# A change to a kernel

A Trainium2 kernel in Tile. Each change is traced through the code before it is run; then its result is given, and at the end why.

## The inputs

From the reference program:

~~~python
D_MODEL = 1024
BATCH = 1
SEQ = 512
DEPTH = 1
DEC_BATCH = 1
DEC_SEQ = 512
PAST_LEN = 128
PLE_DIM = 256
M_HEADS = 4
M_QK = 128
M_V = 256
M_CHUNK = 64
M_CONV = 5
A_HEADS = 8
A_NOPE = 128
A_ROPE = 64
A_V = 128
Q_LORA = 256
KV_LORA = 256
ROPE_THETA = 10000.0
Q_BLOCK = 128
D_FF = -(-(8 * D_MODEL) // (3 * 256)) * 256
EPS = 1e-6
M_QK_W = 2 * M_HEADS * M_QK
M_V_W = M_HEADS * M_V
M_GATE_W = 4 * M_HEADS
MERGE_W = 2 * D_MODEL
IN_SIZES = (M_QK_W, M_V_W, M_V_W, M_GATE_W, Q_LORA, KV_LORA, A_ROPE, MERGE_W)
IN_W = M_QK_W + 2 * M_V_W + M_GATE_W + Q_LORA + KV_LORA + A_ROPE + MERGE_W
kernel_name = "hybrid_mlstm_mla_encoder"
_drawn_inputs = setup_inputs
def setup_inputs(seed: int = 0) -> dict:
    key = jax.random.key(seed)
    ks = jax.random.split(key, 32)
    def nrm(k, shape, scale):
        return jax.random.normal(k, shape, jnp.float32) * scale
    def gain(k, shape):
        return 1.0 + 0.05 * jax.random.normal(k, shape, jnp.float32)
    i_bias = nrm(ks[10], (DEPTH, 2 * M_HEADS), 0.1)
    f_bias = 3.0 + nrm(ks[11], (DEPTH, 2 * M_HEADS), 0.5)
    return {
        "x_prompt": nrm(ks[0], (BATCH, SEQ, D_MODEL), 1.0),
        "x_sample": nrm(ks[1], (DEC_BATCH, DEC_SEQ, D_MODEL), 1.0),
        "p_prompt": nrm(ks[2], (DEPTH, BATCH, SEQ, PLE_DIM), 1.0),
        "p_sample": nrm(ks[3], (DEPTH, DEC_BATCH, DEC_SEQ, PLE_DIM), 1.0),
        "g_mix": gain(ks[4], (DEPTH, D_MODEL)),
        "w_in": nrm(ks[5], (DEPTH, D_MODEL, IN_W), D_MODEL ** -0.5),
        "b_gate": jnp.concatenate([i_bias, f_bias], axis=-1),
        "conv_w": nrm(ks[6], (DEPTH, M_CONV, M_QK_W), M_CONV ** -0.5),
        "g_mhead": gain(ks[7], (DEPTH, M_V_W)),
        "w_mo": nrm(ks[8], (DEPTH, M_V_W, D_MODEL), M_V_W ** -0.5),
        "g_q": gain(ks[9], (DEPTH, Q_LORA)),
        "w_uq": nrm(ks[12], (DEPTH, Q_LORA, A_HEADS * (A_NOPE + A_ROPE)), Q_LORA ** -0.5),
        "g_kv": gain(ks[13], (DEPTH, KV_LORA)),
        "w_ukv": nrm(ks[14], (DEPTH, KV_LORA, A_HEADS * (A_NOPE + A_V)), KV_LORA ** -0.5),
        "w_ao": nrm(ks[15], (DEPTH, A_HEADS * A_V, D_MODEL), (A_HEADS * A_V) ** -0.5),
        "w_out": nrm(ks[16], (DEPTH, D_MODEL, D_MODEL), D_MODEL ** -0.5),
        "g_ffn": gain(ks[17], (DEPTH, D_MODEL)),
        "w_gate": nrm(ks[18], (DEPTH, D_MODEL, D_FF), D_MODEL ** -0.5),
        "w_up": nrm(ks[19], (DEPTH, D_MODEL, D_FF), D_MODEL ** -0.5),
        "w_down": nrm(ks[20], (DEPTH, D_FF, D_MODEL), D_FF ** -0.5),
        "w_ple": nrm(ks[21], (DEPTH, PLE_DIM, D_MODEL), PLE_DIM ** -0.5),
        "w_ple_gate": nrm(ks[22], (DEPTH, D_MODEL, D_MODEL), D_MODEL ** -0.5),
        "g_final": gain(ks[23], (D_MODEL,)),
    }
def setup_inputs(seed=0):
    import zlib
    import numpy as np
    out = dict(_drawn_inputs(seed))
    spreads = {}
    factors = {'g_mhead': 17.293, 'g_q': 8.0, 'g_kv': 8.0, 'g_ffn': 6.006}
    for name, (base, spread) in spreads.items():
        noise = np.random.default_rng([zlib.crc32(name.encode()), seed]).standard_normal(out[name].shape)
        drawn = base * np.exp(spread * noise) if base else spread * noise
        out[name] = __import__('jax').numpy.asarray(drawn.astype(out[name].dtype))
    for name, factor in factors.items():
        out[name] = (out[name] * factor).astype(out[name].dtype)
    return out
~~~

## The kernel

This version passes the check below. Parts that the changes do not touch are left out, as marked.

~~~python
from contextlib import ExitStack
import concourse.bass as bass
import concourse.tile as tile
from concourse import mybir
from concourse._compat import with_exitstack
F32 = mybir.dt.float32
F32R = mybir.dt.float32r
I32 = mybir.dt.int32
AF = mybir.ActivationFunctionType
ALU = mybir.AluOpType
PSUM = bass.MemoryType.PSUM
DRAM = bass.MemoryType.DRAM
P = 128
T = 512
NB = T // P
G = 2
D = 1024
KD = D // P
# ... lines 19 to 23 left out
NEG = -1.0e30
# ... lines 25 to 30 left out
NCOL = 80
W8 = {}
for _n in ["gate"]:
    W8[_n] = 0
for _h in range(MH):
    for _i, _n in enumerate(["q", "k", "v0", "v1", "o0", "o1"]):
        W8[f"{_n}{_h}" if len(_n) == 1 else f"{_n[0]}{2 * _h + int(_n[1])}"] = 1 + 6 * _h + _i
for _i in range(2):
    W8[f"cq{_i}"] = 25 + _i
    W8[f"ckv{_i}"] = 27 + _i
for _i in range(8):
    W8[f"gm{_i}"] = 29 + _i
    W8[f"ga{_i}"] = 37 + _i
    W8[f"mo{_i}"] = 45 + _i
    W8[f"ao{_i}"] = 53 + _i
    W8[f"out{_i}"] = 61 + _i
    W8[f"pg{_i}"] = 69 + _i
for _i in range(NF):
    W8[f"fg{_i}"] = 77 + _i
    W8[f"fu{_i}"] = 77 + NF + _i
NW8 = 77 + 2 * NF
FWD_OFF = [0, 4, 7, 9]
BWD_OFF = [0, 1, 3, 6]
@with_exitstack
def encoder_kernel(ctx: ExitStack, tc: tile.TileContext, a):
    nc = tc.nc
    pinned = [False]
    class Engine:
        def __init__(self, e):
# ... lines 60 to 72 stand in the diff
    ids = [0]
    def nm(s):
        ids[0] += 1
        return f"{s}_{ids[0]}"
    class Slots:
        def __init__(self, name, side=None, **bufs):
            self.ctx = ExitStack()
            self.pool = self.ctx.enter_context(tc.tile_pool(name=name, bufs=1, side=side, reuse_waits="tile"))
# ... lines 81 to 85 left out
    WP = Slots("WP", wst=2, whi=2, wlo=2)
    EV = Slots("EV", ch=2, bk=2)
# ... lines 88 to 94 left out
            t = self.tags[n]
            return self.pool.tile([P, T], F32, name=nm(n), tag=t, bufs=self.bufs[t])
    pb = [None]
    def banks(name, bufs, **tags):
        if pb[0]:
            pb[0].ctx.close()
        pb[0] = Banks(name, bufs, tags) if name else None
    def bank(n="mm"):
# ... lines 103 to 109 stand in the diff
        return cols[:, o : o + 1]
    one = cp.tile([P, 1], F32, name="one")
    GP.memset(one, 1.0)
    onesr = cp.tile([P, P], F32R, name="onesr")
    GP.tensor_copy(out=onesr, in_=one.to_broadcast([P, P]))
    ones = onesr.bitcast(F32)
    rcol = [cp.tile([P, 2 * NB], F32, name=f"rcol{g}") for g in range(G)]
    hg = cp.tile([P, 8], F32, name="hg")
    V.tensor_scalar(out=hg, in0=cols[:, 24:32], scalar1=0.5, scalar2=None, op0=ALU.mult)
    def lo_of(out, src, hi, e=V):
        e.tensor_tensor(out=out, in0=src, in1=hi.bitcast(F32), op=ALU.subtract)
    def split(src, sl, tag, n, e=V):
        hi = sl(tag, n + "h", F32R)
        S.copy(hi, src)
        lo = sl(tag, n + "l", F32R)
        lo_of(lo, src, hi, e)
        return hi, lo
# ... lines 127 to 133 stand in the diff
        lo_of(lo[:, :n], st[:, :n], hi[:, :n])
        return hi, lo
    last_mm = [None]
    def proj1(w, x, nk=KD, off=0, bn="mm", tok=slice(0, T), mid=None):
        whi, wlo = w
        bk = bank(bn)[:, tok]
        for k in range(nk):
            c = slice(off + k * P, off + (k + 1) * P)
            if mid and k == nk - 3:
                mid()
            hi, lo = (v[:, tok] for v in x[k])
            E.matmul(bk, whi[:, c], hi, start=k == 0, stop=False)
            E.matmul(bk, whi[:, c], lo, start=False, stop=False)
            last_mm[0] = E.matmul(bk, wlo[:, c], hi, start=False, stop=k == nk - 1)
        return bk
    def w8(name):
        return weight(a["w8"][W8[name]])
    def rsqrt(src, n, scale):
# ... lines 152 to 155 left out
        V.tensor_scalar(out=v, in0=src, scalar1=scale, scalar2=EPS, op0=ALU.mult, op1=ALU.add)
        sh = tl("ri", I32)
        V.tensor_scalar(out=sh, in0=v.bitcast(I32), scalar1=1, scalar2=None, op0=ALU.logical_shift_right)
        y0 = tl("ry", I32) if w == 8 else sh
        V.tensor_scalar(out=y0, in0=sh, scalar1=-1, scalar2=MAGIC, op0=ALU.mult, op1=ALU.add)
        y = y0.bitcast(F32)
        t = tl("rt")
        V.tensor_tensor(out=t, in0=y, in1=y, op=ALU.mult)
        V.tensor_tensor(out=t, in0=t, in1=v, op=ALU.mult)
        t2 = tl("ru")
        V.scalar_tensor_tensor(out=t2, in0=t, scalar=-10.0 / 3, in1=t, op0=ALU.add, op1=ALU.mult)
        y1 = tl("rx") if w == 8 else y
        V.scalar_tensor_tensor(out=y1, in0=t2, scalar=5.0, in1=y, op0=ALU.add, op1=ALU.mult)
        t = tl("rt")
        V.tensor_tensor(out=t, in0=y1, in1=y1, op=ALU.mult)
        V.scalar_tensor_tensor(out=t, in0=t, scalar=-27.0 / 1024, in1=v, op0=ALU.mult, op1=ALU.mult)
        y2 = tl("rw") if w == 8 else t2
        V.scalar_tensor_tensor(out=y2, in0=t, scalar=0.5625, in1=y1, op0=ALU.add, op1=ALU.mult)
# ... lines 174 to 181 left out
    def spread(r, diag, b0=0, nb=NB):
        rh = sm.tile([P, 8], F32R, name=nm("rh"), tag="rh", bufs=2)[:, 0 : 2 * nb]
        V.tensor_copy(out=rh, in_=r)
        rl = sm.tile([P, 8], F32, name=nm("rl"), tag="rl", bufs=2)[:, 0 : 2 * nb]
        V.tensor_tensor(out=rl, in0=r, in1=rh.bitcast(F32), op=ALU.subtract)
        bc = bank("rbc")[:, b0 * P : (b0 + nb) * P]
        for i, v in enumerate((rh.bitcast(F32), rl)):
            dg = diag()[:, 0 : nb * P]
            V.tensor_tensor(
                out=dg.rearrange("p (a b) -> p a b", a=nb),
                in0=ident[:, None, :].to_broadcast([P, nb, P]),
# ... lines 193 to 197 left out
    def spread_f32(r, b0=0, nb=NB, bn="rbc"):
        bc = bank(bn)
        for i in range(nb):
            E.matmul(
                bc[:, (b0 + i) * P : (b0 + i + 1) * P], r[:, 2 * i : 2 * i + 1].to_broadcast([P, P]), ident,
# ... lines 203 to 215 left out
        def add(self, src, keep=False, tok=slice(0, T)):
            q = self.sl(self.tag, "sq")
            S.activation(out=q[:, tok], in_=src[:, tok], func=AF.Square)
            if self.sq and not keep:
                V.tensor_tensor(out=self.sq[0][:, tok], in0=self.sq[0][:, tok], in1=q[:, tok], op=ALU.add)
            else:
                self.sq.append(q)
        def rstd_bank(self, n, b0=0, nb=NB):
            return rstd_bank(self.sq, n, self.sl, None, b0, nb)
    def gsplit(src, gcol, sl, tag, n):
        hi = sl(tag, n + "h", F32R)
        S.activation(out=hi, in_=src, func=AF.Copy, scale=gcol)
        lo = sl(tag, n + "l", F32R)
        V.scalar_tensor_tensor(out=lo, in0=src, scalar=gcol, in1=hi.bitcast(F32), op0=ALU.mult, op1=ALU.subtract)
        return hi, lo
    LAT = Slots("LAT", "right", raw=8)
    H = Slots("H", h=32, rs=2)
    MC = Slots("MC", sel=2)
    X0 = Slots("X0", x=16, raw=2, tr=15)
    R = Slots("R", "right", r=12, tr=2)
    h, rs1 = [], []
    xs = [[X0("x", "x") for _ in range(KD)] for _ in range(G)]
    def split_x(g):
        h.append([gsplit(xs[g][k], col("g_mix", k), H, "h", "h") for k in range(KD)])
    def norm_x(g):
        q = xs[g]
        for k in range(KD):
            if k in (2, 5):
                GP.tensor_tensor(out=q[k], in0=q[k], in1=q[k], op=ALU.mult)
            else:
                S.activation(out=q[k], in_=q[k], func=AF.Square)
        for i, j, e in ((2, 5, GP), (0, 1, V), (3, 4, GP), (6, 7, V), (0, 3, V), (2, 6, V), (0, 2, V)):
            e.tensor_tensor(out=q[i], in0=q[i], in1=q[j], op=ALU.add)
        t = H("rs", "rs1")
# ... lines 250 to 259 stand in the diff
        return t
    early = {}
    split_x(0)
# ... lines 263 to 269 stand in the diff
    early["cq0", 1] = raw(proj1(wq, h[1]))
    norm_x(0)
    norm_x(1)
    def hproj(w, g, out, bk=None):
        V.tensor_tensor(out=out, in0=rs1[g], in1=proj1(w, h[g]) if bk is None else bk, op=ALU.mult)
        return out
    gsd = [dr.tile([64, T], F32, name=f"gsd{g}") for g in range(G)]
    rid = [dr.tile([16, T], F32, name=f"rid{i}") for i in range(2)]
    lfd = dr.tile([16, T], F32, name="lfd")
    for g in range(G):
        s = EV("ch", "gsb")
        V.tensor_tensor(out=s, in0=early["gate", g], in1=rs1[g], op=ALU.mult)
        S.activation(out=s, in_=s, func=AF.Identity, bias=col("b_gate"))
# ... lines 283 to 290 stand in the diff
            early[n, g] = raw(proj1(w, h[g]))
    X0.close()
    nmr = MC.pool.tile([P, T], F32R, name="nmr")
    mcols = [MC.pool.tile([P, 5, NB, 2, 4], F32, name=f"mcols{g}") for g in range(G)]
    identr = MC.pool.tile([P, P], F32R, name="identr")
    V.tensor_copy(out=identr, in_=ident)
    aug = MC.pool.tile([P, 2, NB, 2], F32, name="aug")
# ... lines 298 to 308 stand in the diff
    def row(n):
        return R("r", n)[0:64]
# ... lines 311 to 317 stand in the diff
    V.reciprocal(out=z, in_=z)
    V.tensor_tensor(out=z, in0=u, in1=z, op=ALU.mult)
    V.tensor_tensor(out=u, in0=z, in1=z, op=ALU.mult)
    V.tensor_scalar(out=q, in0=u, scalar1=1.0 / 17, scalar2=None, op0=ALU.mult)
    for n in (15, 13, 11, 9, 7, 5, 3):
        V.scalar_tensor_tensor(out=q, in0=q, scalar=1.0 / n, in1=u, op0=ALU.add, op1=ALU.mult)
# ... lines 324 to 336 stand in the diff
    ri = row("ri")
    rf = row("rf")
    flip(rf, rf_n)
    flip(ri, ri_n)
    b = row("b")
    rmask = row("rm")
    GP.memset(rmask, 1.0)
    GP.memset(rmask.rearrange("p (a b) -> p a b", a=NB)[:, :, 0:1], 0.0)
    V.tensor_tensor_scan(out=b, data0=rmask, data1=rf, initial=0.0, op0=ALU.mult, op1=ALU.add)
    A = [row(f"A{d}") for d in range(NB)]
    V.tensor_tensor(out=A[0], in0=ri, in1=b, op=ALU.subtract)
    M = row("M")
    mprev = sm.tile([64, 4], F32, name="mprev")
    GP.memset(mprev, 0.0)
# ... lines 351 to 358 left out
    for d in range(1, NB):
        GP.tensor_copy(out=A[d][:, (NB - d) * P : T], in_=A[0][:, (NB - d) * P : T])
# ... lines 361 to 370 left out
    V.tensor_tensor(out=em, in0=b, in1=M, op=ALU.add)
    S.activation(out=em, in_=em, func=AF.Exp, scale=-1.0)
    V.tensor_scalar(out=M, in0=M, scalar1=-1.0, scalar2=None, op0=ALU.mult)
# ... lines 374 to 376 left out
    V.tensor_tensor(out=nmr[64:128], in0=Mn, in1=nmr[0:64].bitcast(F32), op=ALU.subtract)
    for d in range(NB + 1):
        src = A[d] if d < NB else em
        fl = row("fl")
        flip(fl, src)
        tp = bank("tpc")
        for j in range(NB):
            E.transpose(tp[:, j * 64 : (j + 1) * 64], fl[:, j * P : (j + 1) * P], ident[0:64, 0:64])
        t4 = tp[:, 0 : NB * 64].rearrange("p (a d x) -> p a d x", a=NB, d=2)
        for g in range(G):
            V.tensor_copy(out=mcols[g][:, d], in_=t4[:, :, :, 4 * g : 4 * g + 4])
    M1 = Slots("M1", qk=8, tr=4, to=4, va=4, S=8)
    R.close()
    M2 = Slots("M2", w=1, ph=2, pl=2, hm=2)
    hzd = [[dr.tile([P, T], F32, name=f"hzd{g}_{c}") for c in range(8)] for g in range(G)]
    mst = [None] * MH
    def mlstm_proj(hd):
        qk = [[None, None] for _ in range(G)]
        for qi, nme in enumerate(["q", "k"]):
            w = w8(f"{nme}{hd}")
            ch = 4 * qi + hd
            for g in range(G):
# ... lines 399 to 401 left out
                S.activation(out=acc, in_=bk, func=AF.Copy, scale=cw[2])
# ... lines 403 to 408 left out
                S.activation(out=bk, in_=acc, func=AF.Tanh, scale=0.5)
# ... lines 410 to 412 left out
        wv = [w8(f"v{2 * hd + c}") for c in range(2)]
        for g in range(G):
            v2 = [M1("va", "va", F32R, (P, NB, 258)) for _ in range(2)]
            for i in range(2):
                GP.tensor_copy(out=v2[i][:, :, 256:258], in_=aug[:, i])
            bks = [bank(), bank()]
            for i in range(NB):
                out = bks[i // 2][:, 256 * (i % 2) : 256 * (i % 2) + 256]
                tb = slice(i * P, (i + 1) * P)
                for k in range(KD):
                    whi, wlo = wv[k // 4]
                    n = slice(256 * (k % 4), 256 * (k % 4) + 256)
                    hi, lo = h[g][k]
                    E.matmul(out, hi[:, tb], whi[:, n], start=k == 0, stop=False)
                    E.matmul(out, lo[:, tb], whi[:, n], start=False, stop=False)
                    E.matmul(out, hi[:, tb], wlo[:, n], start=False, stop=k == KD - 1)
            for i in range(NB):
# ... lines 430 to 432 left out
                S.activation(out=hi_, in_=src, func=AF.Copy, scale=sc)
                V.scalar_tensor_tensor(
                    out=lo_, in0=src, scalar=sc, in1=hi_.bitcast(F32), op0=ALU.mult, op1=ALU.subtract
# ... lines 436 to 438 left out
        for g in range(G):
            (qh, ql), (kh, kl) = qk[g]
            st = []
            for j in range(NB):
# ... lines 443 to 447 left out
                s = M1("S", "st")
                S.activation(out=s, in_=bk, func=AF.Copy, scale=0.25 * P**-0.5)
                st.append(s)
            sts.append(st)
        to = [[None] * 2 for _ in range(G)]
        for c in range(2):
            w = w8(f"o{2 * hd + c}")
# ... lines 455 to 460 stand in the diff
        st = sts[g]
        hm = M2("hm", "hm", F32, (P, NB, 256))
        ssq = sm.tile([P, NB], F32, name=nm("ssm"), tag="ssm", bufs=2)
        dn = sm.tile([P, 2 * NB], F32, name=nm("dn"), tag="dn", bufs=2)
        rc = sm.tile([P, 2 * NB], F32, name=nm("rc"), tag="rc", bufs=2)
        for d in range(2):
            sel = MC("sel", "sel", F32R, (P, P))
            rw = 32 * d + 4 * g + hd
            GP.tensor_copy(out=sel, in_=esel[:, rw : rw + 1].to_broadcast([P, P]))
# ... lines 470 to 481 left out
            for j in range(NB):
                blocks = range(j, NB) if d == 0 else range(0, j + 1)
                for n, i in enumerate(blocks):
                    src = b1 if i == j else b0
                    S.activation(
# ... lines 487 to 489 left out
                        bias=mcols[g][:, abs(i - j), j, d, hd : hd + 1],
                    )
                lo_i, hi_i = blocks[0], blocks[-1] + 1
                cc = slice(offs[j] * P, (offs[j] + len(blocks)) * P)
                V.tensor_tensor(out=w[:, cc], in0=w[:, cc], in1=st[j][:, lo_i * P : hi_i * P], op=ALU.mult)
            S.copy(phi, w)
            lo_of(plo, w, phi)
            for i in range(NB):
# ... lines 498 to 515 left out
                if d == 0:
                    S.activation(out=hm[:, i, :], in_=bk[:, 0:256], func=AF.Copy, scale=rc[:, e : e + 1])
# ... lines 518 to 520 left out
                        op0=ALU.mult, op1=ALU.add,
                    )
                    S.activation(out=bk[:, 0:256], in_=hm[:, i, :], func=AF.Square, accum_out=ssq[:, i : i + 1])
        rs = rsqrt(ssq, NB, 1.0 / 256)
        for i in range(NB):
            V.tensor_scalar(out=hm[:, i, :], in0=hm[:, i, :], scalar1=rs[:, i : i + 1], scalar2=None, op0=ALU.mult)
        for c in range(2):
            tp = bank("ht")
# ... lines 529 to 536 stand in the diff
        for j, (n, gn, g) in enumerate(pairs):
            sq = [M1("tr", "sq") for _ in range(2)]
            for i in range(2):
                S.activation(out=sq[i], in_=early[f"{n}{i}", g], func=AF.Square)
            GP.tensor_tensor(out=sq[0], in0=sq[0], in1=sq[1], op=ALU.add)
            sumsq(pc[:, 8 * j : 8 * j + 8], sq[:1])
        ro = sm.tile([P, 32], F32, name="ro")
        for j, (n, gn, g) in enumerate(pairs):
# ... lines 545 to 556 left out
    for hd in range(MH):
        for g in range(G):
            if (hd, g) == LATN:
                lat_norms()
            mlstm_chain(hd, g)
        if hd < MH - 1:
            mlstm_proj(hd + 1)
    tmd = [[dr.tile([P, T], F32, name=f"tmd{g}_{c}") for c in range(KD)] for g in range(G)]
    tad = [[dr.tile([P, T], F32, name=f"tad{g}_{c}") for c in range(KD)] for g in range(G)]
    def merge_gate(name, dst, c):
        w = w8(f"{name}{c}")
# ... lines 568 to 574 stand in the diff
    M2.close()
    M1.close()
    MC.close()
    banks("P2", dict(mm=2, pj=1, sc=2, tp=2, av=1), mm="mm", pj="pj", sc="sc", tp="pt", av="av")
    Q = Slots("Q", tr=3, qkv=12, qst=4, p=3, ph=1, pl=1)
    QL = Slots("QL", lat=16)
    lat = {}
    for n in ("ckv", "cq"):
        lat[n] = [[split(early[f"{n}{i}", g], QL, "lat", n) for i in range(2)] for g in range(G)]
    LAT.close()
    WX = Slots("WX", "right", wst=2, s3=2, wp=1)
    vd = [[dr.tile([NB, P, T], F32, name=f"vd{g}{i}") for i in range(2)] for g in range(G)]
    for half in range(2):
        whi, wlo = weight(a["wv"][half])
        for g in range(G):
            for i in range(NB):
                bk = bank()
                for k in range(2):
                    n = slice(T * k, T * k + T)
                    hi, lo = (x[:, i * P : (i + 1) * P] for x in lat["ckv"][g][k])
                    E.matmul(bk, hi, whi[:, n], start=k == 0, stop=False)
                    E.matmul(bk, lo, whi[:, n], start=False, stop=False)
# ... lines 597 to 608 stand in the diff
        V.tensor_tensor(out=r[0:n], in0=src[0:n], in1=cos[0:n], op=ALU.mult)
        s = Q("tr", "rs")
        for i in range(nblk):
            o = i ^ 1
            V.tensor_tensor(
                out=s[32 * o : 32 * o + 32], in0=src[32 * i : 32 * i + 32], in1=sin[32 * i : 32 * i + 32], op=ALU.mult
            )
        V.tensor_tensor(out=r[0:n], in0=r[0:n], in1=s[0:n], op=ALU.add)
        return r
# ... lines 618 to 624 stand in the diff
        for o in (0, 64):
            S.copy(kh[o : o + 64], r[0:64])
        for o in (0, 64):
            V.tensor_tensor(out=kl[o : o + 64], in0=r[0:64], in1=kh[0:64].bitcast(F32), op=ALU.subtract)
        kst.append((kh, kl))
    scale = (128 + 64) ** -0.5
    qst = [[None] * 2 for _ in range(G)]
    def attn_proj(hd, g, wa):
        if hd % 2 == 0:
            r = rope(proj1(wa, lat["cq"][g], 2, 0, "pj"), 4)
            st0 = Q("qst", "qs0", F32R)
            st1 = Q("qst", "qs1", F32R)
            S.copy(st0[0:64], r[0:64])
            S.copy(st1[64:128], r[64:128])
            V.tensor_tensor(out=st0[64:128], in0=r[0:64], in1=st0[0:64].bitcast(F32), op=ALU.subtract)
            V.tensor_tensor(out=st1[0:64], in0=r[64:128], in1=st1[64:128].bitcast(F32), op=ALU.subtract)
            qst[g] = [st0, st1]
        qn = split(proj1(wa, lat["cq"][g], 2, 256, "pj"), Q, "qkv", "qn")
# ... lines 643 to 649 stand in the diff
        (qh, ql), (nh, nl), (vh, vl), q2 = ops
        kh, kl = kst[g]
        ph = Q("ph", "aph", F32R, (P, NB, T))
        pl = Q("pl", "apl", F32R, (P, NB, T))
        for i in range(NB):
            c = slice(i * P, (i + 1) * P)
            bk = bank("sc")
            E.matmul(bk, qh[:, c], nh, start=True, stop=False)
# ... lines 658 to 663 left out
            V.tensor_scalar(out=mx[:, 1:2], in0=mx[:, 0:1], scalar1=-scale, scalar2=None, op0=ALU.mult)
            p = Q("p", "p")
            S.activation(out=p, in_=bk, func=AF.Exp, bias=mx[:, 1:2], scale=scale, accum_out=mx[:, 2:3])
            V.reciprocal(out=mx[:, 3:4], in_=mx[:, 2:3])
            if i != 1:
                S.activation(out=p, in_=p, func=AF.Copy, scale=mx[:, 3:4])
            else:
                V.tensor_scalar(out=p, in0=p, scalar1=mx[:, 3:4], scalar2=None, op0=ALU.mult)
            tp = bank("pt")
            for j in range(NB):
                E.transpose(tp[:, j * P : (j + 1) * P], p[:, j * P : (j + 1) * P], ident)
            tp3 = tp.rearrange("p (a b) -> p a b", a=NB)
            S.copy(ph[:, :, c], tp3)
            lo_of(pl[:, :, c], tp3, ph[:, :, c])
        ob = bank("av")
        for j in range(NB):
            c = slice(j * P, (j + 1) * P)
            E.matmul(ob, vh[:, c], ph[:, j], start=j == 0, stop=False)
            E.matmul(ob, vl[:, c], ph[:, j], start=False, stop=False)
# ... lines 683 to 692 stand in the diff
    def op(name, n, dt):
        return (H if name in ("P1", "P2", "P7", "P6") else late["OP"])("h", n, dt)
    class Ops:
        def __init__(self, raw, tmp, sums):
            self.raw, self.tmp, self.sums = raw, tmp, sums
            self.r, self.t, self.x = {}, {}, {}
        def get(self, n, k):
            if (n, k) not in self.r:
                self.r[n, k] = self.raw({"a": 0, "b": 1, "c": 0, "d": 1}[n], k + 4 * (n in "cd"))
            return self.r[n, k]
        def part(self, name, k):
            if name in ("P1", "P2", "P3"):
# ... lines 705 to 711 stand in the diff
                add(out=t, in0=t, in1=self.get("a", k), op=ALU.subtract)
            elif name == "P5":
# ... lines 714 to 721 stand in the diff
            for k in ks:
                if len(x) == k:
                    src = self.part(name, k)
                    hi = op(name, "xh", F32R)
                    S.copy(hi, src)
                    lo = op(name, "xl", F32R)
                    lo_of(lo, src, hi)
                    x.append((hi, lo))
# ... lines 730 to 734 left out
    def wsplit(src):
        n, t = src.shape[-1], wpair()
        hi, lo = t[:, 0:n], t[:, n : 2 * n]
        S.copy(hi, src)
        lo_of(lo, src, hi)
        return hi, lo
    class Seven:
        def __init__(self, srcs, kh, ops, out):
            n = kh * P
# ... lines 744 to 753 stand in the diff
                src = a11
            elif name == "P2":
                src = a12
            elif name == "P7":
                src = WX("s3", "s3")[:, :n]
                GP.tensor_tensor(out=src, in0=a11, in1=a21, op=ALU.add)
                GP.tensor_tensor(out=a21, in0=a21, in1=a22, op=ALU.add)
            elif name == "P6":
                GP.tensor_tensor(out=a11, in0=a11, in1=a21, op=ALU.add)
                src = a11
            elif name == "P5":
                src = a21
            elif name == "Q4":
                src = a22
            else:
                GP.tensor_tensor(out=a12, in0=a12, in1=a11, op=ALU.add)
                src = a12
            return wsplit(src)
        def product(self, name):
            whi, wlo = self.weights(name)
            b, first = {"P1": ("b1", 1), "P6": ("b1", 0), "P5": ("b1", 0), "P3": ("b1", 0), "P2": ("b0", 1),
                        "P7": ("b2", 1), "Q4": ("b2", 0)}[name]
            if first:
                self.bk[b] = bank(b)
            bk = self.bk[b]
            sk = dict(skip_group_check=True)
            for k in range(self.kh):
                c = slice(k * P, (k + 1) * P)
                hi, lo = self.ops.x[name][k]
# ... lines 783 to 788 stand in the diff
        if head:
            order = [(0, "P1"), (0, "P2"), (1, "P1"), (1, "P2"), (0, "P7"), (0, "P6"), (0, "P5"), (0, "Q4"), (1, "P7"), (0, "P3")]
        for i in range(1 if head else 0, len(quads)):
            for n in ("P6", "+P1", "P5", "+P2", "Q4", "+P7", "P3"):
                if n[0] != "+":
                    order.append((i, n))
# ... lines 795 to 807 stand in the diff
            if name in ("P1", "P6", "P5"):
                t = late["OP"]("ev", "u")
                S.copy(t, bk["b1"])
                keep[name] = t
            if name in ("P2", "P5", "Q4"):
                t = keep[{"P2": "P1", "P5": "P5", "Q4": "P6"}[name]]
                b = bk["b0" if name == "P2" else "b2"]
                V.tensor_tensor(out=t, in0=b, in1=t, op=ALU.add if name == "P2" else ALU.subtract)
                put({"P2": (0, 0), "P5": (1, 1), "Q4": (1, 0)}[name], t)
            if name == "P3":
                put((0, 1), bk["b1"])
        return out
    evn = [0]
    def ev4(n):
        evn[0] += 1
# ... lines 823 to 836 stand in the diff
        merge_gate(*bulk.pop(0))
    for hd in range(AH):
        if hd < AH - 1:
            wa = weight(a["wa"][hd + 1])
# ... lines 841 to 852 stand in the diff
    Q.close()
    late["OP"] = Slots("OP", h=24, sg=4, ev=8)
    z1d = [[dr.tile([P, T], F32, name=f"z1d{g}_{c}") for c in range(KD)] for g in range(G)]
    yr = [[None] * KD for _ in range(G)]
    banks("PF", dict(b0=2, b1=3, b2=2, sp=1), b0="b0", b1="b1", b2="b2", sp="sp")
    def put_z(c):
        def put(at, t):
# ... lines 860 to 866 stand in the diff
            cc, g = c + 4 * at[0], at[1]
            z = load4(z1d[g][cc])
            y = load(tad[g][cc], late["OP"] if c == 0 else X2, "sg" if c == 0 else "x")
            V.scalar_tensor_tensor(out=y, in0=y, scalar=1.0, in1=t, op0=ALU.add, op1=ALU.mult)
            V.tensor_tensor(out=y, in0=y, in1=z, op=ALU.add)
            yr[g][cc] = y
        return put
    oops = Ops(lambda g, k: load(ozd[g][k], X2, "x"), lambda: late["OP"]("ev", "t"), lambda n: V if n == "P7" else GP)
    def pair(kind, c, ops, put):
        return ops, lambda: Seven([a["w8"][W8[f"{kind}{i}"]] for i in (c, c + 4)], 4, ops, outputs(put))
    chain([pair("mo", c, hops, put_z(c)) for c in range(4)] + [pair("ao", c, oops, put_y(c)) for c in range(4)])
    y = [[None] * KD for _ in range(G)]
    for g in range(G):
        for k in (0, 4, 1, 5, 2, 6, 3, 7):
            t = yr[g][k]
            hi = H("h", "yh", F32R)
            S.activation(out=hi, in_=t, func=AF.Copy, scale=0.5)
            lo = H("h", "yl", F32R)
            V.scalar_tensor_tensor(out=lo, in0=t, scalar=0.5, in1=hi.bitcast(F32), op0=ALU.mult, op1=ALU.subtract)
            y[g][k] = (hi, lo)
    OP = late["OP"]
    banks("P3", dict(mm=5, tp=1, bc=2), mm="mm", tp="ssc", bc="rbc")
# ... lines 889 to 902 left out
        V.scalar_tensor_tensor(out=t, in0=x2[g][k], scalar=col("g_ffn", k), in1=rs2[g], op0=ALU.mult, op1=ALU.mult)
        return t
    h2 = Ops(hn, lambda: OP("ev", "t"), lambda n: GP if n == "Q4" else V)
    def spread2(g):
        rs2[g] = spread_f32(r2[g])
    def out_proj(g, c, mid=None):
        bk = proj1(w8(f"out{c}"), y[g], mid=mid)
        x = load(a[f"x{g}"][c], X2, "x", "x2")
        V.tensor_tensor(out=x, in0=x, in1=bk, op=ALU.add)
# ... lines 912 to 915 left out
    pp, wple = [], []
    for c in range(KD):
        pinned[0] = c == KD - 1
        out_proj(1, c, {0: lambda: sums(0), 1: lambda: spread2(0)}.get(c))
        if c == 0:
            inv(0)
        if 2 <= c < 6:
            h2.need("P1", [c - 2])
            h2.need("P2", [c - 2])
        if c == 3:
            pp = [[split(load(a[f"p{g}"][k], OP, "ev"), OP, "h", "pl") for k in range(2)] for g in range(G)]
# ... lines 927 to 933 stand in the diff
    todo = [(c, g) for c in range(KD) for g in range(G)]
# ... lines 935 to 946 stand in the diff
    inv(1)
    emb(1)
    spread2(1)
    emb(2)
    for k in range(4):
        h2.get("b", k)
        h2.get("d", k)
        emb(1)
        h2.need("P7", [k])
        emb(1)
    emb(len(todo))
    pinned[0] = False
    for n in ("P6", "P3", "P5", "Q4"):
        h2.need(n)
    banks("PF", dict(b0=2, b1=3, b2=2, sp=1), b0="b0", b1="b1", b2="b2", sp="sp")
    actd = {}
    sgn = [0]
    def sg_tile():
        sl_, tag = ((H, "rs"), (OP, "sg"), (EV, "ch"), (OP, "sg"), (EV, "bk"))[sgn[0] % 5]
        sgn[0] += 1
        return sl_(tag, "sg")
    def gate_up(f1, f2):
        sg, ac = {}, {}
        def gate(at, t):
            sg[at] = sg_tile()
            S.activation(out=sg[at], in_=t, func=AF.Silu)
        def up(at, t):
            e = V if at == (0, 1) else GP
            e.tensor_tensor(out=sg[at], in0=sg[at], in1=t, op=ALU.mult)
            ac[at] = sg[at]
            if len(ac) == 4:
                a_, b_, c_, d_ = (ac[x] for x in ((0, 0), (0, 1), (1, 0), (1, 1)))
                t1, t3, t2, t4 = (OP("ev", "t") for _ in range(4))
                GP.tensor_tensor(out=t1, in0=a_, in1=b_, op=ALU.subtract)
                GP.tensor_tensor(out=t3, in0=b_, in1=d_, op=ALU.subtract)
                GP.tensor_tensor(out=t2, in0=t3, in1=a_, op=ALU.subtract)
# ... lines 983 to 989 stand in the diff
    class Loaded:
        def __init__(self, f0, nk):
            self.f0, self.nk, self.x = f0, nk, {}
        def need(self, name):
            if name not in self.x:
                self.x[name] = []
                for j in range(self.nk):
                    src = load(actd[self.f0 + j, name], OP, "ev")
                    hi = op(name, "xh", F32R)
                    S.copy(hi, src)
                    lo = op(name, "xl", F32R)
                    lo_of(lo, src, hi)
                    self.x[name].append((hi, lo))
    def add_to(c1, c2):
        def put(to, b, op=ALU.add):
            V.tensor_tensor(out=to, in0=to, in1=b, op=op)
        def out(name, bk):
            if name == "P1":
                put(x2[0][c1], bk["b1"])
            elif name == "P2":
                put(x2[0][c1], bk["b0"])
            elif name == "P6":
                put(x2[0][c2], bk["b1"], ALU.subtract)
            elif name == "P5":
                put(x2[1][c2], bk["b1"], ALU.subtract)
                put(x2[1][c2], bk["b2"])
            elif name == "Q4":
                put(x2[0][c2], bk["b2"])
            elif name == "P3":
# ... lines 1019 to 1026 left out
    quads, f0 = [], 0
    for nf in FF_PARTS:
        for j in range(nf // 2):
            quads += gate_up(f0 + j, f0 + j + nf // 2)
        f0 += nf
    f0 = 0
    for pi, nf in enumerate(FF_PARTS):
        quads += down(pi, f0, nf // 2)
        f0 += nf
    chain(quads, head=True)
    banks("P4", dict(mm=5, tp=1, bc=2), mm="mm", tp="ssc", bc="rbc")
    x3 = [[None] * KD for _ in range(G)]
    for c in range(KD):
        for g in range(G):
            x3[g][c] = split(x2[g][c], H, "h", "x")
# ... lines 1042 to 1048 stand in the diff
        for k in range(KD):
            if mid and k == 4:
                mid()
            whi, wlo = ws[k // 4]
            c = slice(k % 4 * P, k % 4 * P + P)
            hi, lo = (v[:, tok] for v in x[k])
            E.matmul(bk, whi[:, c], hi, start=k == 0, stop=False)
            E.matmul(bk, whi[:, c], lo, start=False, stop=False)
            E.matmul(bk, wlo[:, c], hi, start=False, stop=k == KD - 1)
        return bk
    def embed(c, g, bk, tok=slice(0, T), bp=None, keep=False):
        bp = load(emd[g][c], OP, "ev") if bp is None else bp
        t, x = sl("h", "pt")[:, tok], x2[g][c][:, tok]
        S.activation(out=t, in_=bk, func=AF.Tanh, scale=0.5)
        V.scalar_tensor_tensor(out=t, in0=t, scalar=1.0, in1=bp[:, tok], op0=ALU.add, op1=ALU.mult)
        V.scalar_tensor_tensor(out=x, in0=t, scalar=0.5, in1=x, op0=ALU.mult, op1=ALU.add)
        ss[g].add(x2[g][c], keep, tok)
    def finish(g, cs, b0=0, nb=NB):
        tok, n = slice(b0 * P, (b0 + nb) * P), nb * P
        per = T // n
        for c0 in range(cs[0], cs[-1] + 1, per):
            ob = sl("h", "o")
            for i in range(per):
                c = c0 + i
                V.scalar_tensor_tensor(
# ... lines 1074 to 1080 stand in the diff
    def spread3(g, b0=0, nb=NB):
        rs2[g] = spread_f32(r2[g], b0, nb)
    for c in range(LEAD):
        w = halves(c)
        for g in range(G):
            embed(c, g, proj2(w, x3[g]))
    for c in range(LEAD, KD):
        embed(c, 0, proj2(halves(c), x3[0]))
    w = halves(LEAD)
    pinned[0] = True
# ... lines 1091 to 1093 left out
        bk = proj2(w, x3[1], mid=(lambda: sums(0)) if s == 0 else (lambda: spread3(0)) if s == 1 else None)
# ... lines 1095 to 1103 left out
    bps = [load(emd[1][c], OP, "ev") for c in range(KD - 2, KD)]
    toks = [slice(0, T // 2), slice(T // 2, T)]
    H0 = NB // 2
    bk = [proj2(ws[0], x3[1], toks[0])]
# ... lines 1108 to 1128 left out
    rs2[1] = rs_
    finish(1, list(range(KD)), H0, H0)
    pinned[0] = False
    OP.close()
    H.close()
    EV.close()
    WP.close()
    X2.close()
# ... lines 1137 to 1142 stand in the diff
    import numpy as np
    f = np.float32
    i = {k: np.asarray(v) for k, v in inputs.items()}
    def chunked(w):
        k, n = w.shape
        return np.ascontiguousarray(w.reshape(k // P, P, n // P, P).transpose(2, 1, 0, 3)).reshape(n // P, P, k)
    def tr(x):
        return np.ascontiguousarray(x.T).reshape(-1, P, T)
# ... lines 1151 to 1157 left out
    for hd in range(MH):
# ... lines 1159 to 1162 left out
    w8 = chunked(np.concatenate(cols_, axis=1))
    for hd in range(MH):
        v = w_in[:, 1024 + 256 * hd : 1024 + 256 * hd + 256].reshape(2, 4, P, 256)
        w8[W8[f"v{2 * hd}"] : W8[f"v{2 * hd}"] + 2] = v.transpose(0, 2, 1, 3).reshape(2, P, D)
    assert w8.shape == (NW8, P, D), w8.shape
# ... lines 1168 to 1174 left out
    for hd in range(AH):
# ... lines 1176 to 1178 left out
    wple = chunked(i["w_ple"][0]).reshape(2, 4, P, 256).transpose(0, 2, 1, 3).reshape(2, P, 1024)
# ... lines 1180 to 1183 left out
    cols = np.zeros((P, NCOL), f)
    def put(name, v):
        o, n = COLS[name]
        cols[:, o : o + n] = v
    for n in ("g_mix", "g_ffn", "g_final", "g_mhead", "g_q", "g_kv"):
        put(n, i[n].reshape(-1, P).T)
    cols[64:72, COLS["b_gate"][0]] = i["b_gate"][0][0:8]
    cols[96:104, COLS["b_gate"][0]] = i["b_gate"][0][8:16]
# ... lines 1192 to 1194 left out
    cos, sin = np.cos(ang).astype(f), np.sin(ang).astype(f)
    s, t = np.meshgrid(ar(P), ar(P), indexing="ij")
    mask = np.stack([np.where(t < s, f(NEG), f(0)), np.where(t > s, f(NEG), f(0))])
    esel = (ar(P)[:, None] % 64 == ar(64)[None, :]).astype(f)
    d = dict(
        x0=tr(i["x_prompt"][0]), x1=tr(i["x_sample"][0]), p0=tr(i["p_prompt"][0, 0]), p1=tr(i["p_sample"][0, 0]),
        w8=w8, wa=wa, wv=wv, wple=wple, cols=cols, ident=np.eye(P, dtype=f),
        cos=np.concatenate([cos] * 4), sin=np.concatenate([sin, -sin] * 2),
        mask=mask, esel=esel,
# ... lines 1204 to 1220 left out
~~~

## The check

Each version is built for the chip and then run in the instruction-level simulator with its race detector on. The run must end, and the outputs must be finite and agree with the reference within bounds. A version can fail by a data race, a semaphore race, a deadlock, NaN or inf, wrong values, a read of memory that it has not written, or a refusal by the build. The simulator fills memory that was never written with NaN and refuses most reads of bytes that still belong to an earlier tile. Tile gives a tile its slot at its first write; tiles of one tag take their slots in the order in which the code first writes them, while other ready work may be reordered; a deadlock over slots is found when the kernel is built.

## Change 1, to the kernel above

~~~diff
--- before.py
+++ after.py
@@ -60,13 +60,19 @@
             self.e = e
         def __getattr__(self, name):
             f = getattr(self.e, name)
+            if not pinned[0]:
+                return f
             def call(*args, **kw):
                 r = f(*args, **kw)
-                if pinned[0]:
-                    tc.keep_in_program_order(r)
+                tc.keep_in_program_order(r)
                 return r
             return call
     V, S, E, GP = (Engine(e) for e in (nc.vector, nc.scalar, nc.tensor, nc.gpsimd))
+    queued = [False]
+    def dma(out, in_):
+        r = nc.sync.dma_start(out, in_)
+        if queued[0]:
+            tc.keep_in_program_order(r)
     cp = ctx.enter_context(tc.tile_pool(name="const", bufs=1))
     sm = ctx.enter_context(tc.tile_pool(name="sm", bufs=1))
     dr = ctx.enter_context(tc.tile_pool(name="dr", bufs=1, space=DRAM))
@@ -103,7 +109,7 @@
         return pb[0](n)
     banks("P1", dict(mm=2, sc=2, tp=2, bc=2), mm="mm", sc="sT nm", tp="ssc tpc vtp ht", bc="bc bd rbc")
     cols = cp.tile([P, NCOL], F32, name="cols")
-    nc.sync.dma_start(cols, a["cols"])
+    dma(cols, a["cols"])
     ident = cp.tile([P, P], F32, name="ident")
     def col(name, i=0):
         o = COLS[name][0] + i
@@ -127,7 +133,7 @@
     def weight(src):
         n = src.shape[-1]
         st = WP("wst", "wst", F32, (P, 1024))
-        nc.sync.dma_start(st[:, :n], src)
+        dma(st[:, :n], src)
         hi = WP("whi", "whi", F32R, (P, 1024))
         S.copy(hi[:, :n], st[:, :n])
         lo = WP("wlo", "wlo", F32R, (P, 1024))
@@ -250,10 +256,10 @@
         S.copy(t, rstd_bank(q[:1], D, X0, rcol[g]))
         rs1.append(t)
     for k in range(KD):
-        nc.sync.dma_start(xs[0][k], a["x0"][k])
+        dma(xs[0][k], a["x0"][k])
         if k == 0:
             wg = w8("gate")
-    nc.sync.dma_start(ident, a["ident"])
+    dma(ident, a["ident"])
     def raw(bk, sl=LAT):
         t = sl("raw", "raw")
         S.copy(t, bk)
@@ -263,7 +269,7 @@
     early["gate", 0] = raw(proj1(wg, h[0]), X0)
     wq = w8("cq0")
     for k in range(KD):
-        nc.sync.dma_start(xs[1][k], a["x1"][k])
+        dma(xs[1][k], a["x1"][k])
     early["cq0", 0] = raw(proj1(wq, h[0]))
     split_x(1)
     early["gate", 1] = raw(proj1(wg, h[1]), X0)
@@ -283,8 +289,8 @@
         for d in range(2):
             for i in range(2):
                 lo = 64 + 32 * i + 4 * d
-                nc.sync.dma_start(rid[i][8 * d + 4 * g : 8 * d + 4 * g + 4], s[lo : lo + 4])
-        nc.sync.dma_start(gsd[g], s[0:64])
+                dma(rid[i][8 * d + 4 * g : 8 * d + 4 * g + 4], s[lo : lo + 4])
+        dma(gsd[g], s[0:64])
     for n in ("cq1", "ckv0", "ckv1"):
         w = w8(n)
         for g in range(G):
@@ -298,11 +304,11 @@
     GP.memset(aug, 0.0)
     GP.memset(aug[:, 0, :, 0:1], 1.0)
     esel = MC.pool.tile([P, 64], F32, name="esel")
-    nc.sync.dma_start(esel, a["esel"])
+    dma(esel, a["esel"])
     masks = []
     for d in range(2):
         st = R("tr", "mst")
-        nc.sync.dma_start(st[:, 0:P], a["mask"][d])
+        dma(st[:, 0:P], a["mask"][d])
         m = MC.pool.tile([P, P], F32R, name=f"mask{d}")
         V.tensor_copy(out=m, in_=st[:, 0:P])
         masks.append(m)
@@ -311,7 +317,7 @@
     def dense(n):
         return R.pool.tile([P, 64], F32, name=n)
     lf, u, z, q = dense("lf"), dense("u"), dense("z"), dense("q")
-    nc.sync.dma_start(lf, rid[1].rearrange("r (c t) -> (r c) t", c=8))
+    dma(lf, rid[1].rearrange("r (c t) -> (r c) t", c=8))
     V.scalar_tensor_tensor(out=u, in0=lf, scalar=-1.0, in1=lf, op0=ALU.mult, op1=ALU.min)
     S.activation(out=u, in_=u, func=AF.Exp)
     V.tensor_scalar(out=z, in0=u, scalar1=2.0, scalar2=None, op0=ALU.add)
@@ -324,13 +330,13 @@
     V.scalar_tensor_tensor(out=q, in0=q, scalar=1.0, in1=z, op0=ALU.add, op1=ALU.mult)
     V.tensor_scalar(out=lf, in0=lf, scalar1=0.0, scalar2=None, op0=ALU.min)
     V.scalar_tensor_tensor(out=lf, in0=q, scalar=-2.0, in1=lf, op0=ALU.mult, op1=ALU.add)
-    nc.sync.dma_start(lfd.rearrange("r (c t) -> (r c) t", c=8), lf)
+    dma(lfd.rearrange("r (c t) -> (r c) t", c=8), lf)
     ri_n = row("rin")
     rf_n = row("rfn")
     for t, r in ((ri_n, rid[0]), (rf_n, lfd)):
         GP.memset(t, 0.0)
         for d in range(2):
-            nc.sync.dma_start(t[32 * d : 32 * d + 8], r[8 * d : 8 * d + 8])
+            dma(t[32 * d : 32 * d + 8], r[8 * d : 8 * d + 8])
     def flip(dst, src):
         V.tensor_copy(out=dst[0:32], in_=src[0:32])
         V.tensor_copy(out=dst[32:64], in_=src[32:64, ::-1])
@@ -455,6 +461,8 @@
             for g in range(G):
                 to[g][c] = hproj(w, g, M1("to", "to"))
                 S.activation(out=to[g][c], in_=to[g][c], func=AF.Tanh, scale=0.5)
+                hc = hg[:, 2 * hd + c : 2 * hd + c + 1]
+                S.activation(out=to[g][c], in_=to[g][c], func=AF.Identity, scale=hc, bias=hc)
         mst[hd] = (sts, va, to)
     def mlstm_chain(hd, g):
         sts, va, to = mst[hd]
@@ -529,8 +537,8 @@
             for i in range(NB):
                 E.transpose(tp[:, i * P : (i + 1) * P], hm[:, i, c * P : (c + 1) * P], ident)
             zt = EV("ch", "hz")
-            V.scalar_tensor_tensor(out=zt, in0=to[g][c], scalar=1.0, in1=tp, op0=ALU.add, op1=ALU.mult)
-            nc.sync.dma_start(hzd[g][2 * hd + c], zt)
+            V.tensor_tensor(out=zt, in0=to[g][c], in1=tp, op=ALU.mult)
+            dma(hzd[g][2 * hd + c], zt)
     def lat_norms():
         pairs = [(n, gn, g) for n, gn in (("ckv", "g_kv"), ("cq", "g_q")) for g in range(G)]
         pc = bank("ssc")
@@ -568,7 +576,7 @@
         for g in range(G):
             t = hproj(w, g, EV("bk", "tg"))
             S.activation(out=t, in_=t, func=AF.Tanh, scale=0.5)
-            nc.sync.dma_start(dst[g][c], t)
+            dma(dst[g][c], t)
     bulk = [(n, d, c) for c in range(KD) for n, d in (("gm", tmd), ("ga", tad))]
     for _ in range(BULK[0]):
         merge_gate(*bulk.pop(0))
@@ -597,12 +605,12 @@
                     E.matmul(bk, hi, wlo[:, n], start=False, stop=k == 1)
                 t = EV(("ch", "bk")[i % 2], "av")
                 S.copy(t, bk)
-                nc.sync.dma_start(vd[g][half][i], t)
+                dma(vd[g][half][i], t)
     ozd = [[dr.tile([P, T], F32, name=f"ozd{g}_{c}") for c in range(AH)] for g in range(G)]
     cos = Q.pool.tile([P, T], F32, name="cos")
-    nc.sync.dma_start(cos, a["cos"])
+    dma(cos, a["cos"])
     sin = Q.pool.tile([P, T], F32, name="sin")
-    nc.sync.dma_start(sin, a["sin"])
+    dma(sin, a["sin"])
     def rope(src, nblk):
         n = 32 * nblk
         r = Q("tr", "rp")
@@ -618,7 +626,7 @@
     kst = []
     for g in range(G):
         gs = Q("tr", "gs")
-        nc.sync.dma_start(gs[0:64], gsd[g])
+        dma(gs[0:64], gsd[g])
         r = rope(gs, 2)
         kh = Q.pool.tile([P, T], F32R, name=f"kh{g}")
         kl = Q.pool.tile([P, T], F32R, name=f"kl{g}")
@@ -643,7 +651,7 @@
         kn = split(proj1(wa, lat["ckv"][g], 2, 512, "pj"), Q, "qkv", "kn")
         vt = Q("tr", "avt")
         c = hd % 4 * P
-        nc.sync.dma_start(vt.rearrange("p (a b) -> p a b", a=NB), vd[g][hd // 4].rearrange("a p c -> p a c")[:, :, c : c + P])
+        dma(vt.rearrange("p (a b) -> p a b", a=NB), vd[g][hd // 4].rearrange("a p c -> p a c")[:, :, c : c + P])
         vn = split(vt, Q, "qkv", "vn", GP)
         return qn, kn, vn, qst[g][hd % 2]
     def attn(hd, g, ops):
@@ -683,10 +691,10 @@
             E.matmul(ob, vh[:, c], pl[:, j], start=False, stop=j == NB - 1)
         o = EV("ch", "oz")
         S.copy(o, ob)
-        nc.sync.dma_start(ozd[g][hd], o)
+        dma(ozd[g][hd], o)
     def load(src, sl=EV, tag="bk", n="ld"):
         t = sl(tag, n)
-        nc.sync.dma_start(t, src)
+        dma(t, src)
         return t
     late = {}
     NAMES = ("P1", "P2", "P7", "P6", "P5", "Q4", "P3")
@@ -705,7 +713,7 @@
                 return self.get({"P1": "a", "P2": "c", "P3": "d"}[name], k)
             add = self.sums(name).tensor_tensor
             if name == "P7":
-                t = self.t[k] = self.tmp()
+                t = self.t[k] = self.tmp() or self.get("b", k)
                 add(out=t, in0=self.get("b", k), in1=self.get("d", k), op=ALU.subtract)
             elif name == "P6":
                 t = self.t[k]
@@ -714,8 +722,9 @@
                 t = self.get("a", k)
                 add(out=t, in0=t, in1=self.get("b", k), op=ALU.subtract)
             else:
-                t = self.t[k]
-                add(out=t, in0=t, in1=self.get("c", k), op=ALU.add)
+                t = self.get("c", k)
+                add(out=t, in0=t, in1=self.get("a", k), op=ALU.subtract)
+                add(out=t, in0=t, in1=self.get("d", k), op=ALU.subtract)
             return t
         def need(self, name, ks=range(4)):
             x = self.x.setdefault(name, [])
@@ -744,10 +753,10 @@
             st = []
             for sl, src in zip((WP, WX), srcs):
                 t = sl("wst", "wst", F32, (P, 1024))
-                nc.sync.dma_start(t[:, : 2 * n], src)
+                dma(t[:, : 2 * n], src)
                 st += [t[:, 0:n], t[:, n : 2 * n]]
             self.st, self.n, self.kh, self.ops, self.out = st, n, kh, ops, out
-            self.bk = {}
+            self.bk, self.hook = {}, None
         def weights(self, name):
             n, (a11, a12, a21, a22) = self.n, self.st
             if name == "P1":
@@ -783,6 +792,8 @@
                 E.matmul(bk, whi[:, c], hi, start=bool(first) and k == 0, stop=False, **sk)
                 E.matmul(bk, whi[:, c], lo, start=False, stop=False, **sk)
                 E.matmul(bk, wlo[:, c], hi, start=False, stop=k == self.kh - 1, **sk)
+            if name == "P3" and self.hook:
+                self.hook()
             self.out(name, self.bk)
     def chain(quads, head=False, look=4):
         order = [(0, n) for n in ("P1", "P2", "P7")]
@@ -795,13 +806,18 @@
                 elif i + 1 < len(quads):
                     order.append((i + 1, n[1:]))
         made = {}
+        queued[0] = False
+        def make(i):
+            if i < len(quads) and i not in made:
+                made[i] = quads[i][1]()
         for at, (q, n) in enumerate(order):
             for i, m in order[at : at + look + 1]:
                 quads[i][0].need(m)
-            for i, m in order[at : at + 2]:
-                if i not in made:
-                    made[i] = quads[i][1]()
+            make(q)
+            if n == "P3":
+                made[q].hook = lambda q=q: make(q + 2)
             made[q].product(n)
+        queued[0] = False
     def outputs(put):
         keep = {}
         def out(name, bk):
@@ -823,14 +839,15 @@
         return EV(("ch", "bk")[evn[0] % 2], n)
     def load4(src):
         t = ev4("ld")
-        nc.sync.dma_start(t, src)
+        dma(t, src)
         return t
+    stage = [(H, "rs"), (H, "rs"), (EV, "bk"), (EV, "bk")]
+    raws = [0]
     def hraw(g, k):
-        t = load(hzd[g][k], X2, "x")
-        S.activation(out=t, in_=t, func=AF.Copy, scale=hg[:, k : k + 1])
-        return t
-    tmps = [(H, "rs"), (H, "rs"), (EV, "bk"), (EV, "bk")]
-    hops = Ops(hraw, lambda: (lambda s: s[0](s[1], "t"))(tmps.pop(0)), lambda n: V if n == "P7" else GP)
+        raws[0] += 1
+        return load(hzd[g][k], *stage[raws[0] % 4])
+    hops = Ops(hraw, None, lambda n: V if n == "P7" else GP)
+    hops.tmp = lambda: None
     wa = weight(a["wa"][0])
     ops = [attn_proj(0, g, wa) for g in range(G)]
     for _ in range(BULK[1]):
@@ -841,12 +858,15 @@
         else:
             QL.close()
             X2 = Slots("X2", "right", x=16)
-            for n in ("P1", "P2", "P7"):
-                hops.need(n)
+            hops.r = {}
+            hops.raw = lambda g, k: load(hzd[g][k], X2, "x")
         for g in range(G):
             attn(hd, g, ops[g])
             if hd < AH - 1:
                 ops[g] = attn_proj(hd + 1, g, wa)
+            if hd in HOPS:
+                for n in ("P1", "P2", "P7", "P6"):
+                    hops.need(n, [2 * HOPS.index(hd) + g])
         for _ in range(BULK[2 + hd]):
             merge_gate(*bulk.pop(0))
     assert not bulk
@@ -860,7 +880,7 @@
             cc, g = c + 4 * at[0], at[1]
             m = load4(tmd[g][cc])
             V.scalar_tensor_tensor(out=m, in0=m, scalar=1.0, in1=t, op0=ALU.add, op1=ALU.mult)
-            nc.sync.dma_start(z1d[g][cc], m)
+            dma(z1d[g][cc], m)
         return put
     def put_y(c):
         def put(at, t):
@@ -927,7 +947,7 @@
         if c == 5:
             st = [sl_("wst", "wst", F32, (P, 1024)) for sl_ in (WX, WX)]
             for i in range(2):
-                nc.sync.dma_start(st[i], a["wple"][i])
+                dma(st[i], a["wple"][i])
             wpn[0] = 2
             wple.append(wsplit(st[0][:, 0:T]))
     emd = [[dr.tile([P, T], F32, name=f"emd{g}_{c}") for c in range(KD)] for g in range(G)]
@@ -935,12 +955,12 @@
     def emb(n):
         for _ in range(n):
             c, g = todo.pop(0)
-            if c // 2 == len(wple):
+            while len(wple) < min(4, c // 2 + 2):
                 i = len(wple)
                 wple.append(wsplit(st[i // 2][:, i % 2 * T : i % 2 * T + T]))
             t = ev4("em")
             S.copy(t, proj1(wple[c // 2], pp[g], 2, (c % 2) * 256))
-            nc.sync.dma_start(emd[g][c], t)
+            dma(emd[g][c], t)
     emb(2)
     sums(1)
     emb(1)
@@ -983,7 +1003,7 @@
                 GP.tensor_tensor(out=t4, in0=t2, in1=c_, op=ALU.add)
                 for n, t_ in zip(NAMES, (a_, c_, t3, t2, t1, t4, d_)):
                     actd[f1, n] = dr.tile([P, T], F32, name=nm("actd"))
-                    nc.sync.dma_start(actd[f1, n], t_)
+                    dma(actd[f1, n], t_)
         def make(kind, put):
             return h2, lambda: Seven([a["w8"][W8[f"{kind}{f}"]] for f in (f1, f2)], 4, h2, outputs(put))
         return [make("fg", gate), make("fu", up)]
@@ -1042,7 +1062,7 @@
     ss = [SumSq(sl, "h") for _ in range(G)]
     def halves(c):
         st = (WP, WX)[c % 2]("wst", "wst", F32, (P, 1024))
-        nc.sync.dma_start(st, a["w8"][W8[f"pg{c}"]])
+        dma(st, a["w8"][W8[f"pg{c}"]])
         return [wsplit(st[:, j * T : (j + 1) * T]) for j in range(2)]
     def proj2(ws, x, tok=slice(0, T), mid=None):
         bk = bank()[:, tok]
@@ -1074,7 +1094,7 @@
                     out=ob[:, i * n : (i + 1) * n], in0=x2[g][c][:, tok], scalar=col("g_final", c), in1=rs2[g],
                     op0=ALU.mult, op1=ALU.mult,
                 )
-            nc.sync.dma_start(
+            dma(
                 a[f"out{g}"][c0 : c0 + per][:, :, tok].rearrange("c p t -> p c t"),
                 ob.rearrange("p (c t) -> p c t", c=per),
             )
@@ -1137,6 +1157,7 @@
     WX.close()
     banks(None, None)
 LEAD = 2
+HOPS = (4, 5)
 LATN = (3, 0)
 BULK = [10, 2, 1, 1, 0, 2, 0, 0, 0, 0]
 def _layout(inputs):
~~~

### Trace

1. Hunks in order.
- `Engine.__getattr__`: returns the raw builder when `pinned[0]` is false; the wrapper otherwise.
- New `dma(out, in_)` and `queued`; every `nc.sync.dma_start` becomes `dma`.
- `mlstm_proj`: an extra Identity on `to`, with `hc` from `hg` as scale and bias. `mlstm_chain`: `zt` becomes a plain product.
- `Ops.part`: P7 takes `self.tmp() or self.get("b", k)`; Q4 is rebuilt from c, a, d.
- `Seven`: a `hook`, called after P3's matmuls. `chain`: Seven objects made by `make(q)` and by the hook for `q + 2`.
- `hraw`: loads into `stage` (H `rs`, EV `bk`) without the scale; `hops.tmp` returns None; at the last head `hops.r` and `hops.raw` are replaced; need calls at heads 4 and 5.
- `emb`: one `wple` split made ahead. `HOPS = (4, 5)` added.

2. Pinning: is any call looked up while unpinned but issued while pinned? `add = self.sums(name).tensor_tensor` is the only held lookup, and nothing between it and its calls writes `pinned`. The sites that set `pinned[0]` lie outside `part`. The wrapper under `pinned` does what it did before.

3. `dma` returns None. No call in the diff uses a result. `queued[0]` is only ever set to False, so no ordering call occurs. The argument order (out, in) is that of the old calls, and the last site passes two positional arguments. `dma` is defined before `cols`, its first use.

4. Moved scale. Before: hzd = (tanh + 1)·tp, then `scale=hg[:, k : k + 1]` on load, where k is the hzd row. Now `hc = hg[:, 2 * hd + c : 2 * hd + c + 1]`, to = hc·tanh + hc = hc(1 + tanh), zt = to·tp, written to `hzd[g][2 * hd + c]`. First trip hd=0, c=0 takes column 0; last hd=3, c=1 takes column 7 of 8. Rows agree. `hg` is written by V at the start. The Trainium skill's ScalarE page gives `func(scale * in + bias)` with `[128,1]` pointer operands for both, so the operands are legal. `zt` reads one SBUF and one PSUM input on V, and the PSUM page permits one PSUM tensor input. The added ACT instruction follows Tanh in place on the same tile; Tile tracks that RAW and the later V read.

5. `Ops` algebra with a real tmp (oops, h2). P7: t = b−d. P6: t = b−d−a. P5: a := a−b. New Q4: c := c−(a−b)−d = c−a+b−d. Old Q4: t+c = b−d−a+c. Equal, provided that P5 precedes Q4 and P6 precedes P5. In `chain` the sequence is P6, P5, Q4, P3; for h2, `("P6", "P3", "P5", "Q4")`. Both hold. P2's split of c comes earlier, and P3 reads d, which Q4 leaves alone. Does `tmp() or ...` misread a tile as false? Nothing printed gives a tile a false value; an ordinary object with a nonzero extent is true. Even if it did fall through, b would be spoiled for P5; no line suggests it.

6. `Ops` for hops, where t is b itself. P7 makes b = b−d, P6 makes b = b−d−a. P5 reads b: is it spoiled? At the last head (hd 7) `hops.r = {}` and `hops.raw = lambda g, k: load(hzd[g][k], X2, "x")`. Only P1, P2, P7, P6 run before that point, so P5's `get("a")` and `get("b")` reload fresh rows, P5 forms a−b, and Q4 reads that cached a with fresh c, d. P3 reads d. The 16 loads fill exactly X2's `x=16`. Closed by the reset of `hops.r`.

7. Need order at HOPS. hd=4: g=0 gives k=0, g=1 gives k=1; hd=5: k=2, 3. `if len(x) == k` holds for each. All four names have 4 entries after hd=5, so the chain's later needs for them add nothing.

8. Stage slots. For k=0: P1 loads a (raws 1, H `rs`), P2 loads c (2, EV `bk`), P7 loads b (3, EV `bk`) and then d (4, stage[0], H `rs`). Four tiles on two tags of two slots each. k=1 starts at raws 5, again index 1: a1 takes d0's slot after P7 of k=0 has read d0. Every wait is for code already written, so no cycle.

9. Who else holds H `rs` and H `h`? `rs1` fills both `rs` slots and `h` fills 32 `h` slots; both are read by `merge_gate`. Bulk has 16 entries: BULK 10 + 2, then hd 0: 1, hd 1: 1, hd 2: 0, hd 3: 2, which makes 16. The last reader is written at hd=3, before hops begins at hd=4. Hops then takes 4 names × 4 k × 2 = 32 `h` tiles, exactly the tag. P5, Q4, P3 go to OP `h`: 3 × 8 = 24, exact.

10. The H `h` tiles are now written k-major. Can oops P1 wait for something that waits for it? Its need is written at (2,Q4), since the four following are P7(3), P3(2), P6(3), P1(4). Should slots rotate in order, oops P1 would take the slots of hops k=0 for P1, P2, P7, P6, so it waits for P6(3). P6(3) needs written operands, weight tiles of other tags and an open bank; nothing there needs oops P1. This region is unpinned, so that work may go ahead.

11. `chain`: quad 0 is made at at=0, quad 1 at (1,P1), quad 2 by P3(0)'s hook, and so on; for the last quads `i < len(quads)` stops it. When quad i+2's DMA is written, P3(i), the last reader of quad i's `wst`, is already written. With two `wst` slots in each pool this waits only backwards. `make(q)` before every product guarantees existence. The hook runs before `self.out`; it only loads weights, which `out` does not touch. In the head order P3(0) comes after (1,P1), so quad 1 exists first.

12. Lifetimes for oops and h2: a now lives until Q4 (in h2 d too), t only until P6. Between P5 and Q4 only OP `h` tiles are added, so no raw slot is asked for in that span. `put_y`'s X2 tiles begin at quad 5, after all oops needs.

13. `emb` is in the pinned region. c=0: len 1 < 2 makes `wple[1]` from st[0] columns 512..1023. c=2 makes `wple[2]` from st[1], c=4 makes `wple[3]`; c=6 is capped at 4. Could `wple[1]` need `wple[0]`'s slot before emb 0 has read it? That is the one ordering hazard, as pinned code cannot be reordered. `wpair` and its counter are left out; `wpn[0] = 2` before `wple[0]` and the tags whi=2, wlo=2, wp=1 suggest a rotation, under which neighbours differ and a third-later tile falls after its predecessor's readers. The printed lines show no cycle.

14. Weighing. The algebra, columns, slot counts and needs all close. The riskiest access is hops P5's read of b after the in-place P7 and P6, closed by `hops.r = {}`. The remaining doubt is the prefetch of `wple` under pinning, whose allocator is not printed. A pass is forecast.

Verdict before the run: it passes the check (chance of passing: 86 in 100).

### Result

The version deadlocked.

~~~text
DeadlockException: Deadlock detected!
Tile xl_2055_11008 (needed by I-11009, InstTensorTensor from kernel.py::126) is waiting for a slot of tag 'h' of pool 'OP' (bufs=24); all of that tag's slots are held by hn_1941_10590, xh_2032_10950, xh_2034_10954, xh_2036_10958, xh_2038_10962, xh_2040_10967, xh_2042_10972, xh_2044_10977, xh_2046_10982, xh_2048_10988, xh_2050_10994, xh_2052_11000, xh_2054_11006, xl_2033_10952, xl_2035_10956, xl_2037_10960, xl_2039_10964, xl_2041_10969, xl_2043_10974, xl_2045_10979, xl_2047_10984, xl_2049_10990, xl_2051_10996, xl_2053_11002.
Tile wst_2132_11491 (needed by I-11492, InstDMACopy from kernel.py::73) is waiting for a slot of tag 'wst' of pool 'WP' (bufs=2); all of that tag's slots are held by wst_2085_11205, wst_2103_11337.
Tile wp_2116_11365 (needed by I-11366, InstTensorCopy from kernel.py::747) is waiting for a slot of tag 'whi' of pool 'WP' (bufs=2); all of that tag's slots are held by wp_2079_11152, wp_2098_11285.
Tile wst_2133_11493 (needed by I-11494, InstDMACopy from kernel.py::73) is waiting for a slot of tag 'wst' of pool 'WX' (bufs=2); all of that tag's slots are held by wst_2086_11207, wst_2104_11339.
Tile b2_2101_11308 (needed by I-11309, InstMatmult from kernel.py::792) is waiting for a slot of tag 'b2' of pool 'PF' (bufs=2); all of that tag's slots are held by b2_2073_11101, b2_2083_11176.
Tile wp_2140_11533 (needed by I-11534, InstTensorCopy from kernel.py::747) is waiting for a slot of tag 'wp' of pool 'WX' (bufs=1); all of that tag's slots are held by wp_2126_11438.
If the tiles on a line above must be live at the same time, raise bufs= for their tag or give some of them another tag.
  line 1238, in kernel: with tile.TileContext(nc, schedule_with_timeline_sim=True) as tc:
~~~

## Why change 1 failed

Another version passed the same check. Against the failing version:

~~~diff
--- before.py
+++ after.py
@@ -721,6 +721,9 @@
             elif name == "P5":
                 t = self.get("a", k)
                 add(out=t, in0=t, in1=self.get("b", k), op=ALU.subtract)
+            elif k in self.t:
+                t = self.t[k]
+                add(out=t, in0=t, in1=self.get("c", k), op=ALU.add)
             else:
                 t = self.get("c", k)
                 add(out=t, in0=t, in1=self.get("a", k), op=ALU.subtract)
@@ -806,7 +809,7 @@
                 elif i + 1 < len(quads):
                     order.append((i + 1, n[1:]))
         made = {}
-        queued[0] = False
+        queued[0] = True
         def make(i):
             if i < len(quads) and i not in made:
                 made[i] = quads[i][1]()
@@ -858,7 +861,7 @@
         else:
             QL.close()
             X2 = Slots("X2", "right", x=16)
-            hops.r = {}
+            hops.r, hops.t = {}, {}
             hops.raw = lambda g, k: load(hzd[g][k], X2, "x")
         for g in range(G):
             attn(hd, g, ops[g])
~~~

The fault is the Q4 branch `t = self.get("c", k)` with its two in-place subtractions, as used by `h2`. Its result stays in the raw tile c. `need` then writes `hi = op(name, "xh", F32R)` and `lo = op(name, "xl", F32R)`, and for P3, P5 and Q4 `op` takes tag `h` of `OP`, which has 24 slots.

Three names × 4 k × 2 make 24 operand tiles, all kept in `self.x` for the coming quads. At the last one 12 `xh` and 11 `xl` stand, 23 tiles, and `hn_1941` is the 24th: the twelfth pair belongs to Q4 with k=3, so this raw tile is c for k=3, the source that `lo_of(lo, src, hi)` must still read. `xl_2055` needs the slot that `hn_1941` gives up only after `xl_2055` has been written. The later message lines (weights, `b2`) are likely the queue behind Q4.

Before the change Q4 wrote into `self.t[k]`, an `ev` tile from `OP("ev", "t")`, so c fell free after the addition. The rule, that a tile's slot returns only after its last reader, is shown by code and message.

The repair's `elif k in self.t` restores that for `h2`: a cure. Clearing `hops.t` keeps `hops` on the three-term form, since its t was b. The other differing line, `queued[0] = True`, only keeps the transfers inside `chain` in program order and frees no slot.

On a chip. The build stops while the instructions are being ordered, so no program exists and nothing reaches a chip.

The trace in hindsight. Step 12 went wrong: "Between P5 and Q4 only OP `h` tiles are added, so no raw slot is asked for in that span." It noted the longer lives of a and d but not that of c, which as Q4's source now lives until its own `xl` is written, and it assumed that `h2`'s raw tiles lie in another tag.

The line that allocates `hn`'s tile is not printed, but the message lists `hn_1941` under `OP` `h`, and elimination points the same way for the 16 together: `X2`'s 16 slots hold `x2`, the P1, P2, P7 and P6 operands fill H's 32, and EV, `sg` and `ev` are too small. In `OP` `h`, 16 raw tiles plus the 8 `pl` tiles of `pp` make exactly 24.

Step 9 counted "3 × 8 = 24, exact" but only for `hops`, whose raws sit in X2. Step 5 tested Q4's algebra and not where its result is stored. Step 14's "slot counts ... all close" is therefore false. Its remaining doubt, the `wple` prefetch under pinning, is not the cause: that code is unchanged in the passing version.

To carry over. When an edit moves a temporary into one of its operands, find the tag of that operand for each user of the class, and count it as still held while the last tile made from it takes its slot; if that operand and the tiles made from it share one tag, a tag that those tiles alone fill exactly then waits for itself.
